# A change to a kernel

A Trainium2 kernel in Tile. Each change is traced through the code before it is run; then its result is given, and at the end why.

## The inputs

From the reference program:

~~~python
D_MODEL = 1024
BATCH = 1
SEQ = 256
DEPTH = 2
DEC_BATCH = 1
DEC_SEQ = 1024
PAST_LEN = 128
N_META = 16
N_EVEN = (DEPTH + 1) // 2
N_ODD = DEPTH // 2
D_A = D_MODEL // 2
S5_GROUP = 16
G_A = D_A // S5_GROUP
S5_STATE = 64
D_B = D_MODEL // 2
H_B = 8
BW_B = D_B // H_B
LRU_C = 8.0
CONV_B = 4
CONV_B_LEFT = 2
D_IN_AB = D_A + 2 * D_B
D_MIX_AB = D_A + D_B
HEAD_DIM = 64
N_Q_HEADS = D_MODEL // HEAD_DIM
N_KV_HEADS = 4
GQ = N_Q_HEADS // N_KV_HEADS
D_QKV = (N_Q_HEADS + 2 * N_KV_HEADS) * HEAD_DIM
WINDOW = 128
BLOCK = 128
D_FF = 2816
CONV_F = 3
EPS = 1e-6
NEG = -1e30
kernel_name = 'hybrid_s5_rglru_swa_encoder'
~~~

The reference program's inputs, by name, type and shape:

~~~text
x_prompt: float32 [1, 256, 1024]
x_sample: float32 [1, 1024, 1024]
meta_tokens: float32 [16, 1024]
norm_mix_g: float32 [2, 1024]
norm_ffn_g: float32 [2, 1024]
final_norm_g: float32 [1024]
w_in_ab: float32 [1, 1024, 1536]
s5_lambda_re: float32 [1, 2, 32, 64]
s5_lambda_im: float32 [1, 2, 32, 64]
s5_log_dt: float32 [1, 2, 32]
s5_b_re: float32 [1, 2, 32, 64, 16]
s5_b_im: float32 [1, 2, 32, 64, 16]
s5_c_re: float32 [1, 2, 32, 16, 64]
s5_c_im: float32 [1, 2, 32, 16, 64]
s5_d: float32 [1, 512]
w_glu: float32 [1, 512, 512]
b_glu: float32 [1, 512]
lru_conv_w: float32 [1, 4, 512]
lru_conv_b: float32 [1, 512]
lru_w_r: float32 [1, 2, 8, 64, 64]
lru_b_r: float32 [1, 2, 512]
lru_w_i: float32 [1, 2, 8, 64, 64]
lru_b_i: float32 [1, 2, 512]
lru_lambda: float32 [1, 2, 512]
w_out_ab: float32 [1, 1024, 1024]
w_qkv: float32 [1, 1024, 1536]
w_o: float32 [1, 1024, 1024]
attn_sink: float32 [1, 16]
w_up: float32 [2, 1024, 5632]
ffn_conv_w: float32 [2, 3, 5632]
ffn_conv_b: float32 [2, 5632]
w_down: float32 [2, 2816, 1024]
~~~

## The kernel

This version passes the check below. Parts that the changes do not touch are left out, as marked.

~~~python
import math
from contextlib import ExitStack
import concourse.bass as bass
import concourse.tile as tile
from concourse import mybir
from concourse.masks import make_identity
F32 = mybir.dt.float32
FR = mybir.dt.float32r
AF = mybir.ActivationFunctionType
ALU = mybir.AluOpType
PSUM = bass.MemoryType.PSUM
DRAM = bass.MemoryType.DRAM
RIGHT = "right"
D = 1024
KD = 8
NM = 16
TA = 272
TB = 1040
COLA = 1
COLB = 274
W = 1316
CH = 438
NCH = 3
DFF = 2816
NF = DFF // 128
EPS = 1e-6
NH = 16
NKV = 4
STAY = (5, 6, 7)
def _tiles():
    out = []
    for col, n in ((COLA, TA), (COLB, TB)):
        base = len(out)
        for t in range(0, n, 128):
            out.append((col + t, min(128, n - t), col + max(0, t - 128), col + min(n, t + 256),
                        base + max(0, t // 128 - 1)))
    return out
TILES = _tiles()
SPLIT = sum(x[0] < COLB for x in TILES)
NT = TA + TB
PIECES = [(COLA, TA, 0), (COLB, 352, TA), (COLB + 352, 344, TA + 352), (COLB + 696, 344, TA + 696)]
NCHS = [(1 + CH * c, CH) for c in range(NCH)]
SEGS = {0: (3, COLA, COLA + TA, 0), 3: (8, COLB, COLB + 640, 3), 7: (12, COLB + 384, COLB + TB, 6)}
HCH = [(1, CH + 2), (CH + 3, CH), (2 * CH + 3, CH - 2)]
OCH = [(1, CH), (CH + 1, CH + 2), (2 * CH + 3, CH - 2)]
LAST = [max(t for t, x in enumerate(TILES) if x[0] < c0 + n) for c0, n in OCH]
BLOCKS = [divmod(x, 10) for x in (81, 82, 1, 11, 2, 12, 20, 30, 21, 31, 22, 32, 90, 40, 50, 91, 92, 41, 51, 60, 70, 61,
                                  71, 42, 52, 62, 72)]
AHEAD, WITH, THEN = 96, 15, 18
VISITS = [(0, 0, 12), (1, 0, 12), (2, 0, 7), (3, 0, 7, 5), (2, 7, 12), (3, 7, 12, 8)]
ORDER, LAG = "a0Pb1Pc2A3", 2
CCH = [(0, 440), (440, 436), (876, 436)]
NK = NT // 8
KA = TA // 8
RND = 1.5 * 2 ** 23
TURN = 6.283184
LRU_C = 8.0
class Trunk:
    def __init__(self, ctx, tc, ins, outs):
        self.ctx, self.tc, self.nc, self.i, self.o = ctx, tc, tc.nc, ins, outs
        pool = lambda n, b, **k: ctx.enter_context(tc.tile_pool(name=n, bufs=b, **k))
        self.const = pool("const", 1)
        self.dram = pool("dram", 1, space=DRAM)
        self.wraw = pool("wraw", 2)
        self.wsp = pool("wsp", 4)
        self.psum = pool("psum", 2, space=PSUM)
        self.turn = {}
        self.stages = [None, None, None]
    def dma(self, out, in_):
        self.nc.sync.dma_start(out=out, in_=in_)
    def bank(self, tags, shape=(128, 512)):
        k = self.turn[tags] = (self.turn.get(tags, -1) + 1) % len(tags)
        return self.psum.tile(list(shape), F32, tag=tags[k], name=f"ps_{tags[k]}")
    def store(self, out, in_, act=False):
        (self.nc.scalar if act else self.nc.gpsimd).dma_start(out=out, in_=in_)
    def setup(self):
        nc, const = self.nc, self.const
        self.ident = const.tile([128, 128], F32, tag="ident", name="ident")
        make_identity(nc, self.ident)
        self.ones = const.tile([128, 128], F32, tag="ones", name="ones")
        nc.vector.memset(self.ones, 1.0)
        self.mhalf = const.tile([128, 1], F32, tag="mhalf", name="mhalf")
        nc.vector.memset(self.mhalf, -0.5)
        self.eps = const.tile([128, 1], F32, tag="eps", name="eps")
        nc.vector.memset(self.eps, EPS)
        self.od = self.dram.tile([D, W], F32, tag="od", name="od")
        self.mu = const.tile([128, 32], F32, tag="mu", name="mu")
        self.rate = const.tile([128, 8], F32, tag="rate", name="rate")
        self.rs = self.dram.tile([NH, 128 * len(TILES)], F32, tag="rs", name="rs")
        self.hsp = self.dram.tile([128, KD, W], F32, tag="hsp", name="hsp")
    def small_vectors(self):
        flat = lambda a: a.rearrange("a b -> (a b)")
        i = self.i
        v = [i["norm_mix_g"][0], i["norm_ffn_g"][0], i["norm_mix_g"][1], i["norm_ffn_g"][1], i["b_glu"][0],
             flat(i["lru_conv_w"][0]), i["lru_conv_b"][0], flat(i["lru_b_r"][0]), flat(i["lru_b_i"][0]),
             flat(i["lru_lambda"][0])]
        self.vec = self.columns(v, "vec")
        self.gn = self.vec[:, 0:32].rearrange("p (l k) -> p l k", k=KD)
        self.bglu, self.cvw, self.cvb = self.vec[:, 32:36], self.vec[:, 36:52], self.vec[:, 52:56]
        self.lbr, self.lbi, self.llam = self.vec[:, 56:64], self.vec[:, 64:72], self.vec[:, 72:80]
        self.cw = [self.columns([flat(i["ffn_conv_w"][l]), i["ffn_conv_b"][l]], f"cw{l}") for l in range(2)]
    def columns(self, vecs, name):
        nc, tc = self.nc, self.tc
        rows = []
# ... lines 105 to 107 left out
        out = self.const.tile([128, len(rows)], F32, tag=name, name=name)
        with tc.tile_pool(name="cl", bufs=2) as p:
            for r0 in range(0, len(rows), 128):
                part = rows[r0:r0 + 128]
                t = p.tile([128, 128], F32, tag="r", name="r")
# ... lines 113 to 124 left out
    def split_tiles(self, pool):
        self.hh = pool.tile([128, KD, W], FR, tag="hh", name="hh")
        self.hl = pool.tile([128, KD, W], FR, tag="hl", name="hl")
    def h_tile(self, pool):
        self.h = pool.tile([128, KD, W], F32, tag="h", name="h")
    def token_jobs(self):
        for col, x, n in ((COLA, self.i["x_prompt"], TA), (COLB, self.i["x_sample"], TB)):
            yield col, self.i["meta_tokens"], 0, NM
            for t in range(0, n - NM, 128):
                yield col + NM + t, x[0], t, 128
    def load_tokens(self):
        nc, tc = self.nc, self.tc
        for c in (0, COLA + TA, COLB + TB, COLB + TB + 1):
            nc.vector.memset(self.h[:, :, c:c + 1], 0.0)
        with tc.tile_pool(name="ld", bufs=3) as p:
            for col, src, t, n in self.token_jobs():
                r = p.tile([128, D], F32, tag="r", name="r")
                self.dma(r[:n], src[t:t + n, :])
                for g in range(2):
                    ps = self.bank("ab", (128, 4, 128))
                    for k in range(4):
                        nc.tensor.transpose(ps[:, k, :n], r[:n, (4 * g + k) * 128:(4 * g + k + 1) * 128],
                                            self.ident[:n, :n])
                    nc.scalar.copy(self.h[:, 4 * g:4 * g + 4, col:col + n], ps[:, :, :n])
    def order(self, ins, before):
        self.tc.add_manual_dep(ins, before, mybir.DependencyInfo(
            mybir.DependencyClass.NoSync, mybir.DependencyReason.DATA), reason="order")
    def rstd(self, v, ss):
        n = ss.shape[0]
        self.nc.vector.tensor_scalar(out=v, in0=ss, scalar1=1.0 / D, scalar2=EPS, op0=ALU.mult, op1=ALU.add)
        self.nc.gpsimd.tensor_tensor(out=v, in0=v, in1=self.mhalf[:n].to_broadcast([n, v.shape[1]]), op=ALU.pow)
    def load_norm(self):
# ... lines 157 to 160 left out
        with tc.tile_pool(name="ln", bufs=2) as p:
            gb = p.tile([128, D], F32, tag="gb", name="gb", bufs=1)
            self.dma(gb, self.i["norm_mix_g"][0].rearrange("(o d) -> o d", o=1).to_broadcast([128, D]))
            for col, src, t, n in self.token_jobs():
                r = p.tile([128, D], F32, tag="r", name="r", bufs=3)
                y = p.tile([128, D], F32, tag="y", name="y")
                ss = p.tile([128, 2], F32, tag="ss", name="ss")
# ... lines 168 to 180 left out
    def unit(self, src, b=128, low=None):
        nc = self.nc
        raw = self.wraw.tile([128, 1024], F32, tag="raw", name="raw")
        hi = self.wsp.tile([128, 1024], FR, tag="whi", name="whi")
        lo = self.wsp.tile([128, 1024], FR, tag="wlo", name="wlo")
        self.dma(raw.rearrange("p (a b) -> p a b", b=b) if b < 1024 else raw, src)
        nc.scalar.copy(hi, raw)
        (low or nc.vector).tensor_tensor(out=lo, in0=raw, in1=hi.bitcast(F32), op=ALU.subtract)
        return hi, lo
    def mm3(self, ps, pairs, extra=()):
        for _ in self.mm3_steps(ps, pairs, extra):
            pass
    def mm3_steps(self, ps, pairs, extra=()):
        nc = self.nc
        n = len(pairs)
        for j, (ah, al, bh, bl) in enumerate(pairs):
            yield nc.tensor.matmul(ps, ah, bh, start=(j == 0), stop=False)
            yield nc.tensor.matmul(ps, ah, bl, start=False, stop=False)
            if j == n - 1:
                for o, a, b in extra:
                    yield nc.tensor.matmul(o, a, b, start=False, stop=False)
            yield nc.tensor.matmul(ps, al, bh, start=False, stop=(j == n - 1))
    def norm(self, which, chunks, spill=False):
        nc, p = self.nc, self.nrm
        tile = lambda tag, n, b=1: p.tile([128, CH + 2], F32, tag=tag, name=tag, bufs=b)[:, :n]
        st = {}
        parts = lambda n: [min(x, n - 110) for x in range(0, n, 110)]
        def square(c):
            c0, n = chunks[c]
            s = slice(c0, c0 + n)
            acc = st[c] = tile("acc", n)
            nc.scalar.activation(out=acc, in_=self.h[:, 0, s], func=AF.Square)
            for k in range(1, KD):
                sq = tile("t", n, 3)
                nc.scalar.activation(out=sq, in_=self.h[:, k, s], func=AF.Square)
                nc.vector.tensor_tensor(out=acc, in0=acc, in1=sq, op=ALU.add)
        def factors(c):
            ps = self.bank("c")
            for i, x in enumerate(parts(chunks[c][1])):
                nc.tensor.matmul(ps[:110, i:i + 1], st[c][:, x:x + 110], self.ones[:, 0:1])
            rs = st[c] = p.tile([128, 4], F32, tag="rs", name="rs", bufs=2)[:110]
            self.rstd(rs, ps[:110, 0:4])
        def spread(c):
            n = chunks[c][1]
            ps = self.bank("c")[:, :n]
            dg = tile("t", 440, 3)[:110].rearrange("p (i x) -> p i x", i=4)
            nc.vector.tensor_tensor(out=dg, in0=self.ident[:110, :110].rearrange("p (o x) -> p o x", o=1).to_broadcast([110, 4, 110]),
                                    in1=st[c].rearrange("p (i o) -> p i o", o=1).to_broadcast([110, 4, 110]), op=ALU.mult)
            for i, x in enumerate(parts(n)):
                nc.tensor.matmul(ps[:, x:x + 110], self.ones[:110], dg[:, i])
            st[c] = tile("y", n, 2)
            nc.scalar.copy(st[c], ps)
        def apply(c):
            c0, n = chunks[c]
            s = slice(c0, c0 + n)
            for k in range(KD):
                t = tile("t", n, 3)
                nc.vector.scalar_tensor_tensor(out=t, in0=self.h[:, k, s], scalar=self.gn[:, which, k:k + 1],
                                               in1=st[c], op0=ALU.mult, op1=ALU.mult)
                nc.scalar.copy(self.hh[:, k, s], t)
                nc.vector.tensor_tensor(out=self.hl[:, k, s], in0=t, in1=self.hh[:, k, s].bitcast(F32),
                                        op=ALU.subtract)
            if spill:
                nc.scalar.dma_start(out=self.hsp[:, :, s], in_=self.h[:, :, s])
            for x in (self.hh, self.hl):
                for q in {0: (0, COLA + TA), 1: (), 2: (COLB + TB, COLB + TB + 1)}[c]:
                    nc.vector.memset(x[:, :, q:q + 1].bitcast(F32), 0.0)
        return square, factors, spread, apply
    def ffn(self, l, norm, after):
        nc, tc = self.nc, self.tc
        wu, wd = self.i["w_up"][l], self.i["w_down"][l]
        cw = self.cw[l].rearrange("p (j m) -> p j m", j=4)
        def up_unit(m):
            return self.unit(wu[:, m * 128:(m + 1) * 128].rearrange("(k p) m -> p k m", p=128))
        with tc.tile_pool(name="act", bufs=6) as ap, tc.tile_pool(name="ft", bufs=2) as p:
            def conv(m, c, hi, lo, tag):
                ps = self.bank("ab")
                s = slice(CH * c, CH * c + CH + 2)
                self.mm3(ps[:, :CH + 2], [(hi[:, k * 128:(k + 1) * 128], lo[:, k * 128:(k + 1) * 128],
                                           self.hh[:, k, s], self.hl[:, k, s]) for k in range(KD)])
                t = p.tile([128, CH], F32, tag=tag, name=tag, bufs=4 if tag == "a" else 2)
                nc.scalar.activation(out=t, in_=ps[:, 1:CH + 1], func=AF.Identity,
                                     scale=cw[:, 1, m:m + 1], bias=cw[:, 3, m:m + 1])
                nc.vector.scalar_tensor_tensor(out=t, in0=ps[:, 0:CH], scalar=cw[:, 0, m:m + 1], in1=t,
                                               op0=ALU.mult, op1=ALU.add)
                nc.vector.scalar_tensor_tensor(out=t, in0=ps[:, 2:CH + 2], scalar=cw[:, 2, m:m + 1], in1=t,
                                               op0=ALU.mult, op1=ALU.add)
                return t
            def gate(f, c, a, ug):
                g = conv(NF + f, c, *ug, "g")
                nc.scalar.activation(out=g, in_=g, func=AF.Gelu_apprx_tanh)
                nc.vector.tensor_tensor(out=g, in0=g, in1=a, op=ALU.mult)
                xh = ap.tile([128, CH], FR, tag="xh", name="xh")
                xl = ap.tile([128, CH], FR, tag="xl", name="xl")
                nc.scalar.copy(xh, g)
                nc.vector.tensor_tensor(out=xl, in0=g, in1=xh.bitcast(F32), op=ALU.subtract)
                return xh, xl
            for f0 in range(0, NF, 2):
                fs = (f0, f0 + 1)
                acts, downs = {}, []
                if f0 == 0:
                    units = [up_unit(m) for m in (0, NF, 1, NF + 1)]
                    for c in range(NCH):
                        for f in fs:
                            if c == 0:
                                norm[2 * f](2)
                            a = conv(f, c, *units[2 * f], "a")
                            if c == 0:
                                norm[2 * f + 1](2)
                            acts[f, c] = gate(f, c, a, units[2 * f + 1])
                else:
                    for f in fs:
                        ua = up_unit(f)
                        a = [conv(f, c, *ua, "a") for c in range(NCH)]
                        ug = up_unit(NF + f)
                        for c in range(NCH):
                            acts[f, c] = gate(f, c, a[c], ug)
                downs = [self.unit(wd[f * 128:(f + 1) * 128, :], b=1024) for f in fs]
                for c in range(NCH):
                    for m in range(KD):
                        ps = self.bank("cd")
                        self.mm3(ps[:, :CH], [(downs[j][0][:, m * 128:(m + 1) * 128],
                                               downs[j][1][:, m * 128:(m + 1) * 128], *acts[f, c])
                                              for j, f in enumerate(fs)])
                        hs = self.h[:, m, 1 + CH * c:1 + CH * (c + 1)]
                        nc.vector.tensor_tensor(out=hs, in0=hs, in1=ps[:, :CH], op=ALU.add)
                        if f0 == NF - 2 and c and m in after:
                            after[m](c - 1)
    def exp_(self, p, x, n, tag, less_one=False):
        v = self.nc.vector
        T = lambda s: p.tile([128, n], F32, tag=f"{tag}{s}", name=f"{tag}{s}")
# ... lines 312 to 321 left out
        ki = p.tile([128, n], mybir.dt.int32, tag=f"{tag}i", name=f"{tag}i")
        v.tensor_copy(ki, k)
        two = ki.bitcast(F32)
# ... lines 325 to 331 left out
    def s5_params(self, keep, p):
        nc, v = self.nc, self.nc.vector
        i = self.i
        N = 32
        T = lambda s, n=N, dt=F32: p.tile([128, n], dt, tag=s, name=s)
        nat = p.tile([N, 2, 128], F32, tag="nat", name="nat")
# ... lines 338 to 343 left out
        ps = self.bank("c")
# ... lines 345 to 377 left out
        P = p.tile([128, 2, 9, N], F32, tag="P", name="P")
# ... lines 379 to 382 left out
        pt = p.tile([128, 4, N], F32, tag="pt", name="pt")
# ... lines 384 to 392 left out
        PX = keep.tile([128, 2, 10, N], F32, tag="PX", name="PX")
# ... lines 394 to 402 left out
        for _ in range(3):
# ... lines 404 to 407 left out
        PW = keep.tile([128, 2, 8, N], F32, tag="PW", name="PW")
        pw = p.tile([128, 8, N], F32, tag="pw", name="pw")
# ... lines 410 to 434 left out
        br, bi, tb = (p.tile([128, N, 16], F32, tag=n, name=n) for n in ("br", "bi", "tb"))
# ... lines 436 to 438 left out
        B = keep.tile([128, 2, N, 16], F32, tag="B", name="B")
# ... lines 440 to 455 left out
        th = keep.tile([128, 3, N], F32, tag="th", name="th")
# ... lines 457 to 460 left out
        dn = p.tile([N, 16], F32, tag="dnat", name="dnat")
        self.dma(dn, i["s5_d"][0].rearrange("(g c) -> g c", c=16))
        ps = self.bank("c")
        nc.tensor.transpose(ps[:16, :N], dn, self.ident[:N, :N])
        dsk = keep.tile([16, N], F32, tag="dsk", name="dsk")
        v.tensor_copy(dsk, ps[:16, :N])
        kt = keep.tile([128, NK], F32, tag="kt", name="kt")
        ki = p.tile([128, NK], mybir.dt.int32, tag="ki", name="ki")
        nc.gpsimd.iota(ki, pattern=[[1, NK]], base=0, channel_multiplier=0)
        v.tensor_copy(kt, ki)
        mk = keep.tile([128, NK], F32, tag="mk", name="mk")
# ... lines 472 to 474 left out
        hp = keep.tile([128, 1], F32, tag="hp", name="hp")
        v.memset(hp, math.pi / 2)
        st = keep.tile([128, 1], F32, tag="st", name="st")
        v.memset(st[0:64], TURN)
        v.memset(st[64:128], -TURN)
        rnd = keep.tile([128, 1], F32, tag="rnd", name="rnd")
        v.memset(rnd, RND)
        return PX, PW, B, th, dsk, kt, mk, hp, st, rnd
    def s5(self, p, params):
        nc, v, i = self.nc, self.nc.vector, self.i
        PX, PW, B, th, dsk, kt, mk, hp, st, rnd = params
        self.yd = self.dram.tile([128, 32, NK], F32, tag="yd", name="yd")
        halves = (slice(0, 64), slice(64, 128))
        big = lambda: p.tile([128, 4 * NK + 2], F32, tag="z", name="z", bufs=5)
        def tables(q):
            g4 = slice(4 * q, 4 * q + 4)
            cn = p.tile([64, 2, 128], F32, tag="cn", name="cn")
# ... lines 492 to 496 left out
            cc = p.tile([128, 2, 4, 16], F32, tag="cc", name="cc", bufs=2)
            nc.scalar.copy(cc.rearrange("p z g c -> p (z g c)"), ps[:, 0:128])
            x = p.tile([128, 2, 4, 10, 16], F32, tag="x", name="x", bufs=2)
            w = p.tile([128, 2, 4, 8, 16], F32, tag="w", name="w")
# ... lines 501 to 516 left out
            es = p.tile([128, 4, 2, 128], F32, tag="es", name="es", bufs=2)
# ... lines 518 to 523 left out
            wt = p.tile([16, 4, 240], F32, tag="wt", name="wt")
# ... lines 525 to 535 left out
            dI = p.tile([16, 4, 16], F32, tag="dI", name="dI")
# ... lines 537 to 539 left out
            T = p.tile([128, 4, 128], F32, tag="T", name="T", bufs=2)
# ... lines 541 to 543 left out
        def turns(b):
            m, f = (p.tile([128, 2, NK], F32, tag=t, name=t) for t in "mf")
# ... lines 546 to 554 left out
            cs = p.tile([128, 2, 2, NK], F32, tag="cs", name="cs", bufs=3)
# ... lines 556 to 558 left out
        def batch(b, x, es, T, u, cs):
            split = lambda t: t[:, 1:1 + 4 * NK].rearrange("p (g z k) -> p g z k", g=2, z=2)
            rot = lambda z, g: cs[:, z, g:g + 1].to_broadcast([128, 2, NK])
            mt = p.tile([128, 2, 2, NK], F32, tag="mt", name="mt")
# ... lines 563 to 598 left out
            ys = p.tile([128, 2, NK], F32, tag="ys", name="ys", bufs=2)
# ... lines 600 to 604 left out
        for q in range(8):
            mine, made = made, tables(q + 1) if q < 7 else None
            yield
            u = p.tile([128, 4, NK], F32, tag="u", name="u", bufs=2)
# ... lines 609 to 614 left out
    def project_in(self, p):
        nc, tc = self.nc, self.tc
        w = self.i["w_in_ab"][0]
        self.ud = self.dram.tile([512, 8, NK], F32, tag="ud", name="ud")
        self.xd = self.dram.tile([512, NT], F32, tag="xd", name="xd")
        self.gd = self.dram.tile([512, NT], F32, tag="gd", name="gd")
        wm = lambda m: self.unit(w[:, m * 128:(m + 1) * 128].rearrange("(k p) m -> p k m", p=128))
        for m in range(12):
# ... lines 623 to 628 left out
            st = p.tile([128, NT], F32, tag="st", name="st")
# ... lines 630 to 646 left out
            yield
    def store_cat(self, rows, t, t0, n):
        for a, b, col in ((0, TA, COLA), (TA, NT, COLB)):
            x, y = max(a, t0), min(b, t0 + n)
            if x < y:
                self.store(self.od[rows, col + x - a:col + y - a], t[:, x - t0:y - t0])
    def glu(self):
        nc, tc = self.nc, self.tc
        w = self.i["w_glu"][0]
        with tc.tile_pool(name="gl", bufs=2) as p:
            yg = p.tile([128, 4, NT], F32, tag="yg", name="yg", bufs=1)
            for blk in range(4):
                yt = p.tile([128, 8, NK], F32, tag="yt", name="yt")
                for g in range(8):
                    self.dma(yt[16 * g:16 * g + 16], self.yd[:, 8 * blk + g].rearrange("(j c) k -> c j k", c=16))
                nc.scalar.activation(out=yg[:, blk].rearrange("p (k j) -> p j k", j=8), in_=yt, func=AF.Gelu_apprx_tanh)
            us = [self.unit(w[256 * a:256 * a + 256].rearrange("(k p) m -> p k m", p=128), b=512) for a in range(2)]
            for t0, n in CCH:
                gh = p.tile([128, 4, 440], FR, tag="gh", name="gh")
                gl = p.tile([128, 4, 440], FR, tag="gl", name="gl")
                for k in range(4):
                    nc.scalar.copy(gh[:, k, :n], yg[:, k, t0:t0 + n])
                    nc.vector.tensor_tensor(out=gl[:, k, :n], in0=yg[:, k, t0:t0 + n], in1=gh[:, k, :n].bitcast(F32),
                                            op=ALU.subtract)
                for m in range(4):
                    ps = self.bank("a")
                    ws = lambda k, x: us[k // 2][x][:, (k % 2) * 512 + m * 128:(k % 2) * 512 + m * 128 + 128]
                    self.mm3(ps[:, :n], [(ws(k, 0), ws(k, 1), gh[:, k, :n], gl[:, k, :n]) for k in range(4)])
                    sg = p.tile([128, 440], F32, tag="sg", name="sg")
                    nc.scalar.activation(out=sg[:, :n], in_=ps[:, :n], func=AF.Sigmoid, bias=self.bglu[:, m:m + 1])
                    nc.vector.tensor_tensor(out=sg[:, :n], in0=sg[:, :n], in1=yg[:, m, t0:t0 + n], op=ALU.mult)
                    self.store_cat(slice(128 * m, 128 * m + 128), sg[:, :n], t0, n)
    def softplus_rate(self, p):
        v = self.nc.vector
        T = lambda s: p.tile([128, 8], F32, tag=s, name=s)
# ... lines 682 to 696 left out
        v.tensor_scalar(out=self.rate, in0=q, scalar1=-LRU_C, scalar2=None, op0=ALU.mult)
    def act_stage(self, stage, **k):
        ins = self.nc.scalar.activation(**k).ins
        if self.stages[0] != stage:
            self.stages = [stage, self.stages[2], None]
        if self.stages[1]:
            self.order(ins, self.stages[1])
        self.stages[2] = ins.name
    def rglru(self, p):
# ... lines 706 to 708 left out
        def front(blk):
            rows = slice(128 * blk, 128 * blk + 128)
            xt = p.tile([128, NT + 6], F32, tag="xt", name="xt")
# ... lines 712 to 715 left out
            wg = p.tile([128, 2, 2, 128], F32, tag="wg", name="wg", bufs=1)
# ... lines 717 to 721 left out
            xc = p.tile([128, NT], F32, tag="xc", name="xc")
# ... lines 723 to 729 left out
            for d in range(2):
                c = 4 * d + blk
                ri = [p.tile([128, NT], F32, tag="g", name="g", bufs=8) for x in range(2)]
# ... lines 733 to 740 left out
        def middle(blk, xc, gates):
            out = []
            for d in range(2):
                r, ig = gates[d]
                a = p.tile([128, NT], F32, tag="a", name="a")
# ... lines 746 to 748 left out
                for x in range(0, NT, NT // 2):
                    x = slice(x, x + NT // 2)
                    m = p.tile([128, NT // 2], F32, tag="m", name="m", bufs=1)
# ... lines 752 to 756 left out
        def back(blk, parts):
            rows = slice(128 * blk, 128 * blk + 128)
            gt = p.tile([128, NT + 6], F32, tag="xt", name="gt")[:, :NT]
# ... lines 760 to 791 left out
    def distance(self, pool):
        nc, tc = self.nc, self.tc
        d = self.nrm.tile([128, CH + 2], F32, tag="acc", name="dist")[:, :384]
        self.sink = pool.tile([128, NH], F32, tag="sink", name="sink")
        self.dma(self.sink, self.i["attn_sink"][0].rearrange("(o h) -> o h", o=1).to_broadcast([128, NH]))
        t = lambda: self.nrm.tile([128, CH + 2], F32, tag="t", name="t", bufs=3)[:, :384]
# ... lines 798 to 805 left out
    def project_v(self, p):
        nc = self.nc
        wq = self.i["w_qkv"][0]
        self.qs = self.dram.tile([2, NH, 64, W], F32, tag="qs", name="qs")
        self.ks = self.dram.tile([2, NKV, 64, W], F32, tag="ks", name="ks")
        self.vs = self.dram.tile([NKV, 128, len(TILES), 128], F32, tag="vs", name="vs")
        uv = [self.unit(wq[512 * j:512 * j + 512, 1280:1536].rearrange("(k p) m -> p k m", p=128), b=256)
              for j in range(2)]
        for t, (col, n, lo, hi, first) in enumerate(TILES):
# ... lines 815 to 822 left out
            st = p.tile([128, NKV, 128], FR, tag="vst", name="vst")
# ... lines 824 to 826 left out
            yield
    def columns_of(self, w, m, low=None):
        return self.unit(w[:, m * 128:(m + 1) * 128].rearrange("(k p) m -> p k m", p=128), low=low)
    def block(self, ps, unit, s):
        hi, lo = unit
        return self.mm3_steps(ps, [(hi[:, k * 128:(k + 1) * 128], lo[:, k * 128:(k + 1) * 128],
                                    self.hh[:, k, s], self.hl[:, k, s]) for k in range(KD)])
    def project_qk(self, m, c, unit):
        nc = self.nc
        c0, n = NCHS[c]
        ps = self.bank("a")
# ... lines 838 to 840 left out
        st = [self.nrm.tile([128, CH + 2], F32, tag="t", name="st", bufs=3)[:, :n].bitcast(FR) for _ in range(2)]
# ... lines 842 to 847 left out
    def attend(self, p, dist, g, t0, t9, *cuts):
# ... lines 849 to 851 left out
        for j in range(4):
            bias.append(p.tile([128, 384], F32, tag="bias", name="bias", bufs=5))
# ... lines 854 to 857 left out
        for t, (col, n, lo, hi, first) in list(enumerate(TILES))[t0:t9]:
            if t in cuts:
                ta, tb = t, cuts[cuts.index(t) + 1]
                dn = p.tile([128, 4 * nt], F32, tag="dn", name="dn", bufs=2)[:, :4 * (tb - ta)]
                nc.gpsimd.memset(dn, 1.0)
                dn = dn.rearrange("p (h t) -> p h t", h=4)
            if t in SEGS:
# ... lines 865 to 868 left out
                kk = p.tile([128, 2, (TA, 656, 656)[x]], FR, tag=f"kk{x}", name=f"kk{x}")
# ... lines 870 to 872 left out
                vv = p.tile([128, (3, 6, 6)[x], 128], FR, tag=f"vv{x}", name=f"vv{x}")
# ... lines 874 to 878 left out
            q = p.tile([128, 4, 128], FR, tag="q", name="q", bufs=3)
# ... lines 880 to 885 left out
            s = p.tile([128, 4, 385], F32, tag="s", name="s", bufs=3)
            mx = p.tile([128, 8], F32, tag="mx", name="mx", bufs=3)
            nc.gpsimd.tensor_copy(s[:n, :, nk:nk + 1], self.sink[:n, 4 * g:4 * g + 4].rearrange("p (h o) -> p h o", o=1))
            def score(j, n=n, nk=nk, lo=lo, hi=hi, off=off, k0=k0, q=q, kk=kk, s=s, mx=mx, t=t, ta=ta, tb=tb, dn=dn):
                h = 4 * g + j
                ps = self.bank("b")
# ... lines 892 to 903 left out
            def turned(x, t=t, ta=ta, tb=tb, dn=dn, n=n, kc=kc, s=s, parts=parts):
# ... lines 905 to 908 left out
                th = p.tile([128, 4, 128], FR, tag="th", name="th", bufs=3)
                tl = p.tile([128, 4, 128], FR, tag="tl", name="tl", bufs=3)
# ... lines 911 to 917 left out
            def values(x, t=t, col=col, n=n, kc=kc, vv=vv, first=first - v0, parts=parts):
# ... lines 919 to 928 left out
                ob = p.tile([64, 4, 128], F32, tag="ob", name="ob", bufs=2)
# ... lines 930 to 934 left out
    def factors(self, dn, g, ta, tb):
        nc = self.nc
        nt = tb - ta
        rn = self.pj.tile([128, NKV, 128], FR, tag="vst", name="rn")[:4 * nt, 0].bitcast(F32)
        ps = self.bank("b")[:4 * nt, :128]
        nc.vector.reciprocal(out=dn, in_=dn)
        nc.tensor.transpose(ps, dn.rearrange("p h t -> p (h t)"), self.ident)
        nc.scalar.copy(rn, ps)
        for j in range(4):
            self.dma(self.rs[4 * g + j, 128 * ta:128 * tb].rearrange("(t i) -> t i", i=128), rn[j * nt:(j + 1) * nt])
    def attention(self, pj, norm):
# ... lines 946 to 949 left out
        units, todo = {}, list(BLOCKS)
        def first(m):
            units[m] = self.columns_of(wq, m, nc.gpsimd)
            for _ in self.project_qk(m, 0, units[m]):
                pass
# ... lines 955 to 963 left out
        def prefetch():
            for m, _ in todo:
                if m not in units and len(units) < 4:
                    units[m] = self.columns_of(wq, m, nc.gpsimd)
            if all(m in units for m, _ in todo):
                for x in (f"o{m}" for m in outs):
                    if x not in units and len(units) < 4:
                        units[x] = self.columns_of(wo, int(x[1:]), nc.gpsimd)
        def filler():
# ... lines 973 to 979 left out
            while outs:
# ... lines 981 to 985 left out
                del units[f"o{m}"]
        def rows(count):
            while count and staged:
                k, c = staged[0]
                if any(x[1] <= c for x in todo) or min(self.closed[k // 2], self.valued[k // 2]) <= LAST[c]:
                    return
                self.stage(self.od, OCH[c], [k], True)
                staged.pop(0)
                count -= 1
        with tc.tile_pool(name="at", bufs=1) as p, tc.manual_schedule(engines={mybir.EngineType.PE}):
# ... lines 996 to 1035 left out
    def out_block(self, m, unit):
        nc = self.nc
        c0, n = OCH[0]
        s = slice(c0, c0 + n)
        r = self.nrm.tile([128, CH + 2], F32, tag="t", name="hr", bufs=3)[:, :n]
        self.dma(r, self.hsp[:, m, s])
        ps = self.bank("a")
        yield from self.block(ps[:, :n], unit, s)
        nc.vector.tensor_tensor(out=r, in0=r, in1=ps[:, :n], op=ALU.add)
        self.store(self.hsp[:, m, s], r)
    def stage(self, src, chunk, ks, scale, tile=None):
        nc = self.nc
        get = lambda tag, b: self.nrm.tile([128, CH + 2], F32, tag=tag, name=tag, bufs=b)
        c0, n = chunk
        s = slice(c0, c0 + n)
        for k in ks:
            r = tile() if tile else get("t", 3)
            for a, b in ((COLA, COLA + TA), (COLB, COLB + TB)):
                a, b = max(a, c0), min(b, c0 + n)
                if a < b:
                    self.dma(r[:, a - c0:b - c0], src[k * 128:(k + 1) * 128, a:b])
            if scale:
                f = get("y", 2)
                for a, b, at in ((COLA, COLA + TA, 0), (COLB, COLB + TB, 128 * SPLIT)):
                    a, b, at = max(a, c0), min(b, c0 + n), at - a
                    for x in range(2):
                        if a < b:
                            self.dma(f[64 * x:64 * x + 64, a - c0:b - c0],
                                     self.rs[2 * k + x:2 * k + x + 1, at + a:at + b].to_broadcast([64, b - a]))
                            if not x:
                                continue
                            nc.vector.tensor_tensor(out=r[:, a - c0:b - c0], in0=r[:, a - c0:b - c0],
                                                    in1=f[:, a - c0:b - c0], op=ALU.mult)
            for q in (COLA + TA, COLB + TB):
                if c0 <= q < c0 + n:
                    nc.gpsimd.memset(r[:, q - c0:q - c0 + 1], 0.0)
            nc.scalar.copy(self.hh[:, k, s], r[:, :n])
            nc.vector.tensor_tensor(out=self.hl[:, k, s], in0=r[:, :n], in1=self.hh[:, k, s].bitcast(F32),
                                    op=ALU.subtract)
    def project_out(self, src, w, residual, norm):
        nc, tc = self.nc, self.tc
        units = {}
        with tc.tile_pool(name="po", bufs=3) as p:
            if residual == "x":
                meta = p.tile([NM, D], F32, tag="meta", name="meta", bufs=1)
                self.dma(meta, self.i["meta_tokens"])
            for c, (c0, n) in enumerate(OCH if residual == "h" else HCH):
                s = slice(c0, c0 + n)
                if residual == "h":
                    nc.gpsimd.dma_start(out=self.h[:, :, s], in_=self.hsp[:, :, s])
                    if c == 0:
                        continue
                rows = []
                for col, x, nt in ((COLA, self.i["x_prompt"], TA), (COLB, self.i["x_sample"], TB)):
                    a, b = max(col, c0), min(col + NM, c0 + n)
                    if residual == "x" and a < b:
                        rows.append((a - c0, b - a, meta))
                    a, b = max(col + NM, c0), min(col + nt, c0 + n)
                    for t in range(a, b if residual == "x" else a, 128):
                        m = min(128, b - t)
                        xr = p.tile([128, D], F32, tag="xr", name="xr", bufs=5)
                        self.dma(xr[:m], x[0, t - col - NM:t - col - NM + m])
                        rows.append((t - c0, m, xr))
                if residual == "x" and c:
                    self.stage(src, (c0, n), [k for k in range(KD) if k not in STAY], False)
                for j, m in enumerate([*range(4, 8), *range(4)] if c == 1 else range(8)):
                    if c and j in (1, 4, 5, 6):
                        norm[max(0, j - 3)](c - 1)
                    if not (c and m in units):
                        if len(units) == 4:
                            units.pop(next(iter(units)))
                        units[m] = self.unit(w[:, m * 128:(m + 1) * 128].rearrange("(k p) m -> p k m", p=128))
                    hi, lo = units[m]
                    ps = self.bank("abcd")
                    extra = [(ps[:, a:a + t], xr[:t, m * 128:(m + 1) * 128], self.ident[:t, :t]) for a, t, xr in rows]
                    self.mm3(ps[:, :n], [(hi[:, k * 128:(k + 1) * 128], lo[:, k * 128:(k + 1) * 128],
                                          self.hh[:, k, s], self.hl[:, k, s]) for k in range(KD)], extra)
                    if residual == "x":
                        nc.scalar.copy(self.h[:, m, s], ps[:, :n])
                    else:
                        nc.vector.tensor_tensor(out=self.h[:, m, s], in0=self.h[:, m, s], in1=ps[:, :n], op=ALU.add)
    def final(self):
        nc = self.nc
        t4 = lambda tag: self.wsp.tile([128, D], FR, tag=tag, name=tag).bitcast(F32)
        jobs = [(COLA + NM + t, self.o["out_0"], t) for t in range(0, TA - NM, 128)]
        jobs += [(COLB + NM + t, self.o["out_1"], t) for t in range(0, TB - NM, 128)]
        fg = []
        def chunk(c):
            if not fg:
                fg.append(t4("wlo"))
                self.dma(fg[0], self.i["final_norm_g"].rearrange("(o d) -> o d", o=1).to_broadcast([128, D]))
            while jobs and jobs[0][0] + 128 <= 1 + CH * (c + 1):
                col, out, t = jobs.pop(0)
                y = t4("whi")
                ss = self.nrm.tile([128, 4], F32, tag="ss", name="ss", bufs=2)
                halves = []
                for g in range(2):
                    ps = self.bank("ab", (128, 4, 128))
                    for k in range(4):
                        nc.tensor.transpose(ps[:, k, :], self.h[:, 4 * g + k, col:col + 128], self.ident)
                    pv = ps.rearrange("p a b -> p (a b)")
                    nc.scalar.activation(out=y[:, g * 512:(g + 1) * 512], in_=pv, func=AF.Square, accum_out=ss[:, g:g + 1])
                    halves.append(pv)
                nc.vector.tensor_tensor(out=ss[:, 2:3], in0=ss[:, 0:1], in1=ss[:, 1:2], op=ALU.add)
                self.rstd(ss[:, 3:4], ss[:, 2:3])
                for g in range(2):
                    q = slice(g * 512, (g + 1) * 512)
                    nc.vector.scalar_tensor_tensor(out=y[:, q], in0=halves[g], scalar=ss[:, 3:4], in1=fg[0][:, q],
                                                   op0=ALU.mult, op1=ALU.mult)
                self.dma(out[0, t:t + 128, :], y)
        return chunk
    def mix(self, es):
        tc = self.tc
        pool = lambda n, b=1, **k: tc.tile_pool(name=n, bufs=b, **k)
        with ExitStack() as right, ExitStack() as left:
            pi = left.enter_context(pool("pi"))
            self.split_tiles(left.enter_context(pool("hn0")))
            a = self.project_in(pi)
            next(a)
            self.load_norm()
            with pool("keep", side=RIGHT) as keep:
                with pool("sa", side=RIGHT) as p:
                    params = self.s5_params(keep, p)
                self.small_vectors()
                with pool("sr") as p:
                    self.softplus_rate(p)
                with pool("s5", side=RIGHT) as p:
                    c = self.s5(p, params)
                    next(c)
                    for m in range(8):
                        next(a)
                        for _ in range(3):
                            next(c)
            b = self.rglru(right.enter_context(pool("rg", 2, side=RIGHT)))
            for m in range(4):
                next(a)
            next(b)
            left.close()
            self.glu()
            self.split_tiles(es.enter_context(pool("hn1")))
            for _ in b:
                pass
            self.stage(self.od, HCH[0], [k for k in range(KD) if k not in STAY], False,
                       lambda: self.wraw.tile([128, 1024], F32, tag="raw", name="r"))
    def run(self, ab=True, attn=True, ffn=True):
        tc = self.tc
        pool = lambda n, **k: tc.tile_pool(name=n, bufs=2 if n == "pj" else 1, **k)
        self.setup()
        with ExitStack() as es:
            if ab:
                self.mix(es)
            else:
                self.small_vectors()
                self.split_tiles(es.enter_context(pool("hn1")))
            self.nrm = es.enter_context(pool("nrm"))
            with pool("h1", side=RIGHT) as hp:
                self.h_tile(hp)
                norm, mixed, final = self.norm(1, HCH), self.norm(2, NCHS, True), self.final()
                if ab:
                    self.project_out(self.od, self.i["w_out_ab"][0], "x", norm)
                else:
                    self.load_tokens()
                    for c in range(2):
                        for f in norm:
                            f(c)
                after = {1: mixed[0], 4: mixed[1], 6: mixed[2]} if attn else {2: final}
                if ffn:
                    self.ffn(0, norm, after)
                else:
                    for c in range(2):
                        for f in after.values():
                            f(c)
                if not attn:
                    return final(2)
            with pool("pj") as pj:
                self.attention(pj, mixed)
            with pool("h2", side=RIGHT) as hp:
                self.h_tile(hp)
                norm, final = self.norm(3, OCH), self.final()
                self.project_out(self.od, self.i["w_o"][0], "h", norm)
                if ffn:
                    self.ffn(1, norm, {2: final})
                else:
                    final(0), final(1)
                final(2)
_OUTS = [((1, 256, 1024), "float32"), ((1, 1024, 1024), "float32")]
def build(tc, ins, outs):
    with ExitStack() as ctx:
        Trunk(ctx, tc, ins, outs).run()
def kernel(**inputs):
    import numpy as _np
    import concourse.bacc as _bacc
    import concourse.tile as _tile
    from concourse import mybir as _mybir
    from concourse.bass_utils import run_bass_kernel_spmd as _run
    nc = _bacc.Bacc("TRN2", target_bir_lowering=False, num_devices=1)
    arrays, ins, outs = {}, {}, {}
    for name, a in inputs.items():
        a = _np.ascontiguousarray(a)
        arrays[f"in_{name}"] = a
        ins[name] = nc.dram_tensor(f"in_{name}", a.shape, _mybir.dt.from_np(a.dtype), kind="ExternalInput").ap()
    for i, (shape, dtype) in enumerate(_OUTS):
        outs[f"out_{i}"] = nc.dram_tensor(f"out_{i}", shape, _mybir.dt.from_np(_np.dtype(dtype)),
                                          kind="ExternalOutput").ap()
    with _tile.TileContext(nc, schedule_with_timeline_sim=True) as tc:
        build(tc, ins, outs)
    r = _run(nc, [arrays], core_ids=[0])
    return tuple(r.results[0][f"out_{i}"] for i in range(len(_OUTS)))
~~~

## The check

Each version is built for the chip and then run in the instruction-level simulator with its race detector on. The run must end, and the outputs must be finite and agree with the reference within bounds. A version can fail by a data race, a semaphore race, a deadlock, NaN or inf, wrong values, a read of memory that it has not written, or a refusal by the build. The simulator fills memory that was never written with NaN and refuses most reads of bytes that still belong to an earlier tile. Tile gives a tile its slot at its first write; tiles of one tag take their slots in the order in which the code first writes them, while other ready work may be reordered; a deadlock over slots is found when the kernel is built.

## Change 1, to the kernel above

~~~diff
--- before.py
+++ after.py
@@ -47,6 +47,7 @@
 BLOCKS = [divmod(x, 10) for x in (81, 82, 1, 11, 2, 12, 20, 30, 21, 31, 22, 32, 90, 40, 50, 91, 92, 41, 51, 60, 70, 61,
                                   71, 42, 52, 62, 72)]
 AHEAD, WITH, THEN = 96, 15, 18
+PARTS = 3
 VISITS = [(0, 0, 12), (1, 0, 12), (2, 0, 7), (3, 0, 7, 5), (2, 7, 12), (3, 7, 12, 8)]
 ORDER, LAG = "a0Pb1Pc2A3", 2
 CCH = [(0, 440), (440, 436), (876, 436)]
@@ -1072,48 +1073,65 @@
             nc.scalar.copy(self.hh[:, k, s], r[:, :n])
             nc.vector.tensor_tensor(out=self.hl[:, k, s], in0=r[:, :n], in1=self.hh[:, k, s].bitcast(F32),
                                     op=ALU.subtract)
-    def project_out(self, src, w, residual, norm):
-        nc, tc = self.nc, self.tc
-        units = {}
-        with tc.tile_pool(name="po", bufs=3) as p:
-            if residual == "x":
-                meta = p.tile([NM, D], F32, tag="meta", name="meta", bufs=1)
-                self.dma(meta, self.i["meta_tokens"])
-            for c, (c0, n) in enumerate(OCH if residual == "h" else HCH):
-                s = slice(c0, c0 + n)
-                if residual == "h":
-                    nc.gpsimd.dma_start(out=self.h[:, :, s], in_=self.hsp[:, :, s])
-                    if c == 0:
-                        continue
+    def out_half(self, p, src, w):
+        nc = self.nc
+        raw = lambda: self.wraw.tile([128, 1024], F32, tag="raw", name="r")
+        units = [self.half_unit(w, 0, j) for j in range(4)]
+        for c0, n in HCH:
+            s = slice(c0, c0 + n)
+            self.stage(src, (c0, n), range(4), False, raw)
+            for j in range(4):
+                q = slice(256 * j, 256 * j + 256)
+                xr = raw().rearrange("p (a b) -> p a b", b=256)
                 rows = []
                 for col, x, nt in ((COLA, self.i["x_prompt"], TA), (COLB, self.i["x_sample"], TB)):
-                    a, b = max(col, c0), min(col + NM, c0 + n)
-                    if residual == "x" and a < b:
-                        rows.append((a - c0, b - a, meta))
                     a, b = max(col + NM, c0), min(col + nt, c0 + n)
-                    for t in range(a, b if residual == "x" else a, 128):
-                        m = min(128, b - t)
-                        xr = p.tile([128, D], F32, tag="xr", name="xr", bufs=5)
-                        self.dma(xr[:m], x[0, t - col - NM:t - col - NM + m])
-                        rows.append((t - c0, m, xr))
-                if residual == "x" and c:
-                    self.stage(src, (c0, n), [k for k in range(KD) if k not in STAY], False)
-                for j, m in enumerate([*range(4, 8), *range(4)] if c == 1 else range(8)):
-                    if c and j in (1, 4, 5, 6):
-                        norm[max(0, j - 3)](c - 1)
-                    if not (c and m in units):
-                        if len(units) == 4:
-                            units.pop(next(iter(units)))
-                        units[m] = self.unit(w[:, m * 128:(m + 1) * 128].rearrange("(k p) m -> p k m", p=128))
-                    hi, lo = units[m]
-                    ps = self.bank("abcd")
-                    extra = [(ps[:, a:a + t], xr[:t, m * 128:(m + 1) * 128], self.ident[:t, :t]) for a, t, xr in rows]
-                    self.mm3(ps[:, :n], [(hi[:, k * 128:(k + 1) * 128], lo[:, k * 128:(k + 1) * 128],
-                                          self.hh[:, k, s], self.hl[:, k, s]) for k in range(KD)], extra)
-                    if residual == "x":
-                        nc.scalar.copy(self.h[:, m, s], ps[:, :n])
-                    else:
-                        nc.vector.tensor_tensor(out=self.h[:, m, s], in0=self.h[:, m, s], in1=ps[:, :n], op=ALU.add)
+                    rows += [(t, min(128, b - t), len(rows) + (t - a) // 128, 0, x[0], t - col - NM)
+                             for t in range(a, b, 128)]
+                rows += [(col, NM, 3, 32, self.i["meta_tokens"], 0) for col in (COLA, COLB) if c0 <= col < c0 + n]
+                for i, (col, m, a, p0, x, t) in enumerate(rows):
+                    if i < 5:
+                        self.dma(xr[p0:p0 + m, a], x[t:t + m, q])
+                for m in range(2 * j, 2 * j + 2):
+                    ps = self.bank("a")
+                    e = slice(128 * (m % 2), 128 * (m % 2) + 128)
+                    extra = [(ps[:, col - c0:col - c0 + t], xr[p0:p0 + t, a, e], self.ident[p0:p0 + t, p0:p0 + t])
+                             for col, t, a, p0, _, _ in rows]
+                    self.mm3(ps[:, :n], self.half_pairs(units[j], m, 0, s), extra)
+                    o = p.tile([128, CH + 2], F32, tag="o", name="o", bufs=1)[:, :n]
+                    nc.scalar.copy(o, ps[:, :n])
+                    self.store(self.hsp[:, m, s], o, True)
+                    yield
+    def half_unit(self, w, k, j):
+        return self.unit(w[128 * k:128 * k + 512, 256 * j:256 * j + 256].rearrange("(k p) m -> p k m", p=128), b=256)
+    def half_pairs(self, unit, m, k0, s):
+        at = lambda k: slice(256 * k + 128 * (m % 2), 256 * k + 128 * (m % 2) + 128)
+        return [(unit[0][:, at(k)], unit[1][:, at(k)], self.hh[:, k0 + k, s], self.hl[:, k0 + k, s]) for k in range(4)]
+    def project_out(self, src, w, half, norm):
+        nc = self.nc
+        units = {}
+        for c, (c0, n) in enumerate(HCH if half else OCH):
+            s = slice(c0, c0 + n)
+            nc.gpsimd.dma_start(out=self.h[:, :, s], in_=self.hsp[:, :, s])
+            if not (half or c):
+                continue
+            if half and c:
+                self.stage(src, (c0, n), [k for k in range(4, KD) if k not in STAY], False)
+            for j, m in enumerate([*range(4, 8), *range(4)] if c == 1 else range(8)):
+                if c and j in (1, 4, 5, 6):
+                    norm[max(0, j - 3)](c - 1)
+                u = m // 2 if half else m
+                if u not in units:
+                    if len(units) == 4:
+                        units.pop(next(iter(units)))
+                    units[u] = self.half_unit(w, 4, u) if half else self.columns_of(w, m)
+                ps = self.bank("abcd")
+                if half:
+                    self.mm3(ps[:, :n], self.half_pairs(units[u], m, 4, s))
+                else:
+                    for _ in self.block(ps[:, :n], units[u], s):
+                        pass
+                nc.vector.tensor_tensor(out=self.h[:, m, s], in0=self.h[:, m, s], in1=ps[:, :n], op=ALU.add)
     def final(self):
         nc = self.nc
         t4 = lambda tag: self.wsp.tile([128, D], FR, tag=tag, name=tag).bitcast(F32)
@@ -1173,9 +1191,14 @@
             left.close()
             self.glu()
             self.split_tiles(es.enter_context(pool("hn1")))
-            for _ in b:
-                pass
-            self.stage(self.od, HCH[0], [k for k in range(KD) if k not in STAY], False,
+            with pool("oh") as p:
+                part = self.out_half(p, self.od, self.i["w_out_ab"][0])
+                for _ in b:
+                    for _ in range(PARTS):
+                        next(part, None)
+                for _ in part:
+                    pass
+            self.stage(self.od, HCH[0], [k for k in range(4, KD) if k not in STAY], False,
                        lambda: self.wraw.tile([128, 1024], F32, tag="raw", name="r"))
     def run(self, ab=True, attn=True, ffn=True):
         tc = self.tc
@@ -1192,7 +1215,7 @@
                 self.h_tile(hp)
                 norm, mixed, final = self.norm(1, HCH), self.norm(2, NCHS, True), self.final()
                 if ab:
-                    self.project_out(self.od, self.i["w_out_ab"][0], "x", norm)
+                    self.project_out(self.od, self.i["w_out_ab"][0], True, norm)
                 else:
                     self.load_tokens()
                     for c in range(2):
@@ -1212,7 +1235,7 @@
             with pool("h2", side=RIGHT) as hp:
                 self.h_tile(hp)
                 norm, final = self.norm(3, OCH), self.final()
-                self.project_out(self.od, self.i["w_o"][0], "h", norm)
+                self.project_out(self.od, self.i["w_o"][0], False, norm)
                 if ffn:
                     self.ffn(1, norm, {2: final})
                 else:
~~~

### Trace

1. The hunks, in order.
- `PARTS = 3`: the number of `out_half` steps per step of `b`.
- New generator `out_half`: four `half_unit` weights (tags `raw`, `whi`, `wlo`), `stage` of k = 0..3 into `hh`/`hl` through tag `raw`, a residual tile `xr` of tag `raw` viewed as [128, 4, 256], PSUM tag `a`, new tile `o` (pool `oh`, `bufs=1`), stores into `hsp`.
- New helpers `half_unit` and `half_pairs`: weight rows `128k..128k+512`, 256 columns.
- `project_out`: pool `po` is gone, `h` is always loaded from `hsp`, and `half` adds k = 4..7.
- `mix`: `part` is interleaved with `b`, and the last `stage` covers k in 4..7 outside `STAY`, so only k = 4.
- `run`: `"x"` becomes `True`, `"h"` becomes `False`.

2. Do the weight views match? `half_unit(w, 0, j)` takes rows 0..511 and 256 columns as `p k m`, shape [128, 4, 256]. `unit` with `b=256` views `raw` as [128, 4, 256]. Weight chunk k sits at columns 256k, and `at(k)` picks the 128 columns of parity `m % 2`. For m = 5: j = 2, weight columns 512..767, odd half 640..767 = 128·5. With `k=4` the rows are 512..1023, paired with `hh[:, 4 + k]`. The indices agree.

3. The rows table by hand. `HCH` = (1, 440), (441, 438), (879, 436).
- Chunk 0, columns 1..440. Prompt: a = 17, b = 273, t = 17 and 145, slots 0 and 1. The comprehension is built before `+=` extends the list, so `len(rows)` stays 0 there. Sample: a = 290, b = 441, t = 290 (128 rows, slot 2) and t = 418 (23 rows, slot 3). Both meta entries qualify: (1, 16, slot 3, p0 32) and (274, 16, slot 3, p0 32).
- Chunk 1, columns 441..878. The prompt range is empty. Sample: 441, 569, 697 and 825 (54 rows), slots 0..3.
- Chunk 2, columns 879..1314. b = 1314: 879, 1007, 1135 and 1263 (51 rows), slots 0..3.

The slot index never passes 3.

4. Does `if i < 5` leave bytes unwritten? In chunk 0, i = 4 loads meta into partitions 32..47 of slot 3, and i = 5 is skipped but reads the same bytes. The 23 sample rows hold partitions 0..22 of that slot, so the two loads are disjoint. Every `extra` read `xr[p0:p0+t, a, e]` matches a load. The source row for t = 418 is 418−274−16 = 128, which is correct.

5. Are the meta matmul operands legal? `xr[32:48, 3, e]` is the stationary operand, `self.ident[32:48, 32:48]` the moving one, and the output `ps[:, col-c0:col-c0+16]` starts at partition 0. The Trainium skill, "TensorE: Matmul & The Clock Gate", puts the row position at the operands' start partition, one of 0/32/64/96. Both start at 32, so the placement is allowed, and the identity slice is a true 16×16 identity.

6. The neighbours on TensorE. In `mm3_steps` the extras are issued back to back, with `start=False`, before the last `matmul(ps, al, bh)`. For chunk 0, m = 0, all go into the one tile `ps = self.bank("a")`, which is one bank:
- rows 0..127 into columns 16..143,
- rows 0..127 into columns 144..271,
- rows 0..127 into columns 289..416,
- rows 0..22 into columns 417..439,
- rows 32..47 into columns 0..15,
- rows 32..47 into columns 273..288.

The fourth matmul has 23 rows from partition 0 and fits row tile 0. The fifth has 16 rows from partition 32, which is row tile 1. Both write 128 output partitions, so they share every quadrant of the bank.

7. Is that pair ordered? The same page states that matmuls in distinct row groups run concurrently, starting a few nanoseconds apart. Program-order start and end therefore does not keep their writes apart. The Trainium skill, "PSUM — Partial Sum Buffer", states that different row tiles may not access one bank at the same time, that software must synchronise them, and that such writes raise the collision error at four or more columns per matmul. Here the widths are 23 and 16 columns, and disjoint columns in the same bank and quadrant still collide. Tile gives two TensorE instructions queue order only, so without a wait or an explicit drain these two row tiles each need their own PSUM tile. No line in `out_half` adds a wait or a second tile. In the old code `meta[:16]` and `self.ident[:t, :t]` all started at partition 0, so this pairing is new. It is a PSUM bank conflict, met at the first `ps` of chunk 0 and again for all eight m.

8. Accumulation bits. The first matmul has `start=(j == 0)` over `ps[:, :n]`, and the extras land inside those n columns, so they add. The pad column 273 (offset 272) and column 1314 get only the product of the columns zeroed by the `memset` in `stage`.

9. Slots. `wsp` has 4 buffers, and `out_half` holds four `whi` and four `wlo` tiles until its last matmul. They take the two slots left by `glu` and two more, all released by earlier work. No printed line asks for another unit inside that window. `rglru`, `front`, `middle` and `back` are partly left out, so their use of `wsp`, `raw` and tag `a` is not traced. Tag `raw` (2 slots) cycles through 4 unit tiles, then 4 stage tiles, then `xr`. Each `xr` is released by its two matmul groups, which need only earlier tiles. `o` waits on its own store, issued on the ACT queue before the next copy. No cycle shows.

10. Writers before readers.
- `od` rows 0..511 come from `store_cat` in `glu`, which precedes `part`.
- `hsp[:, m, s]` is stored for m = 0..7 over columns 1..1314, exactly the ranges that `project_out` loads, and `for _ in part` drains the generator first.
- `hh[:, 0:4]` is staged in `out_half` and later overwritten by `apply`, after its readers.
- `hh[:, 4]` is staged for chunk 0 in `mix` and for chunks 1 and 2 in `project_out`.
- The writers of k = 5..7 are in left-out lines.

11. The units cache in `project_out`. With `half`, u takes 0..3 and nothing is evicted. Without it, chunk 1 loads 4..7, then 0..3 evict them in order. Chunk 2 reuses 0..3, then 4..7 evict 0..3. `if u not in units` equals the old test once c ≥ 1. `block` reproduces the old pairs.

12. Space. `oh` adds 440·4 = 1760 bytes per partition while `rg` and `hn1` are live. The total cannot be formed from the printed lines, so a refusal remains possible but unshown.

13. Weighing. Indices, slots and first writes close on the printed lines. What stays open is step 7: a row-tile-0 matmul followed directly by row-tile-1 matmuls into one bank, with no wait. It comes from code order on one engine, so it holds on every schedule, at the first group of chunk 0. A space refusal would come earlier but is only possible. The forecast is a PSUM bank conflict reported as a data race.

Verdict before the run: it fails with a data race (chance of passing: 30 in 100).

### Result

The version failed with a data race.

~~~text
PsumBankConflict: PSUM bank conflict (core 0): PE WRITE(ps_a_4015) and the earlier PE WRITE(ps_a_4015) both use PSUM bank 6, partitions 0-31, and nothing orders them: the earlier instruction is PE instruction #1821 and engine PE is only synchronized with PE instructions through #1792. PSUM collision: two Tensor Engine matmuls from different row tiles (stationary operands at SBUF partitions 0 and 32, tiling mode 32x128) write the same PSUM bank quadrant (partitions 0-127 and 0-127) without ordering. The PE array runs different row tiles of one tiling mode concurrently; on trn2 this is NRT error 1004 (PSUM_COLLISION) at 4 or more fp32 columns per matmul and silently wrong sums at 1-2 columns.
Prior Instruction I-4030 :  PE Matmult wait:S[DMAHW5_49]>=528 out=[dt.float32@ps_a_4015_set+417:[[512, 128], [1, 23]]] in=[dt.float32@ident_69_set:[[128, 23], [1, 23]], dt.float32@r_4009_set+768:[[1024, 23], [1, 128]]] start_tensor_calc=False stop_tensor_calc=False tile_size=(32, 128) tile_position=(0, 0) 
Current Instruction I-4031 :  PE Matmult wait:S[DMAHW6_49]>=528 out=[dt.float32@ps_a_4015_set:[[512, 128], [1, 16]]] in=[dt.float32@ident_69_set+4128:[[128, 16], [1, 16]], dt.float32@r_4009_set+33536:[[1024, 16], [1, 128]]] start_tensor_calc=False stop_tensor_calc=False tile_size=(32, 128) tile_position=(32, 0) 
~~~

## Trying a fix

Step 7 found it: I-4030 is the 23-row matmul at `ps` offset 417, tile position (0, 0); I-4031 is the meta matmul, (32, 0). The `32` in the meta rows sets it off. Stacking meta directly below those 23 rows lets both contractions start at partition 0 without another tile.

~~~diff
--- before.py
+++ after.py
@@ -1089,5 +1089,5 @@
                     rows += [(t, min(128, b - t), len(rows) + (t - a) // 128, 0, x[0], t - col - NM)
                              for t in range(a, b, 128)]
-                rows += [(col, NM, 3, 32, self.i["meta_tokens"], 0) for col in (COLA, COLB) if c0 <= col < c0 + n]
+                rows += [(col, NM, 3, rows[-1][1], self.i["meta_tokens"], 0) for col in (COLA, COLB) if c0 <= col < c0 + n]
                 for i, (col, m, a, p0, x, t) in enumerate(rows):
                     if i < 5:
@@ -1096,5 +1096,5 @@
                     ps = self.bank("a")
                     e = slice(128 * (m % 2), 128 * (m % 2) + 128)
-                    extra = [(ps[:, col - c0:col - c0 + t], xr[p0:p0 + t, a, e], self.ident[p0:p0 + t, p0:p0 + t])
+                    extra = [(ps[:, col - c0:col - c0 + t], xr[:p0 + t, a, e], self.ident[:p0 + t, p0:p0 + t])
                              for col, t, a, p0, _, _ in rows]
                     self.mm3(ps[:, :n], self.half_pairs(units[j], m, 0, s), extra)
~~~

Meta fills partitions 23..38 of slot 3. Its matmuls read the written partitions 0..38, and `ident[:39, 23:39]` selects the 16 meta rows while adding zero times finite sample rows. All stationary operands now start at partition 0. No space or tile is added. The 39-row matmul may use a taller row tile next to the 23-row one, but both start at row 0. A later fault hidden by the early stop is the main remaining risk. Chance of passing: 84 in 100.

The patched version passed the check.

The pass confirms that the reported pair no longer conflicts and that no fault hidden behind it shows in the check; the patched version was not run on a chip. The patch cures the fault: the second row tile is gone, with no wait or tile added. It gives up only the short contraction, since each meta matmul now also multiplies the 23 sample rows by zero. The interleaving and the single residual tile stay.

## Why change 1 failed

The deciding rule comes from the message and from the PSUM skill page cited in step 7: different row tiles of one tiling mode must not write one bank quadrant unordered. The only printed wait on the later matmul is for a DMA semaphore, which says nothing of the earlier matmul's completion. Before the change, `meta` was a tile of its own, so every extra operand started at partition 0.

A chip would be harmed: that page reports error 1004 at four or more columns when such writes overlap, and both writes are wider than that (not run on a chip).

The trace in hindsight. Steps 6 and 7 decided it, and both hold.

Step 7 left unstated that both matmuls share one tiling mode, which the message gives. That the conflict recurs "for all eight m" follows from the code, but the run stopped at the first.

The space doubt of step 12 is settled: the version built and reached the simulator. Steps 9 and 10 rested partly on left-out lines (`rglru`, `front`, `middle`, `back`, the writers of k = 5..7); the patched version keeps that interleaving and staging and passed, which closes those doubts for the check.

To carry over. When a change packs a small matmul operand into spare partitions of a tile, so that it starts at partition 32, 64 or 96, check the neighbouring matmuls of the same tile size that write the same 32-partition quadrant of the same PSUM bank. There, different row tiles need separate PSUM tiles, a wait on completion or an explicit drain; or let the operands start in the same row tile.
